# A change to a kernel

A Trainium2 kernel in raw Bass. Each change is traced through the code before it is run; then its result is given, and at the end why.

## The inputs

From the reference program:

~~~python
D_MODEL = 1024
BATCH = 1
SEQ = 256
DEPTH = 2
N_HEADS = 16
N_KV_HEADS = 4
HEAD_DIM = D_MODEL // N_HEADS
GROUP = N_HEADS // N_KV_HEADS
QKV_DIM = (N_HEADS + 2 * N_KV_HEADS) * HEAD_DIM
ROT_DIM = HEAD_DIM // 4
ROPE_THETA = 500000.0
MOBA_BLOCK = 256
MOBA_TOPK = 3
MOBA_QCHUNK = 16
SWA_WINDOW = 128
D_FF = 3584
N_EXPERTS = 8
TOP_K = 2
PLE_DIM = 256
LN_EPS = 1e-5
N_EVEN = (DEPTH + 1) // 2
N_ODD = DEPTH // 2
DN_HEADS = 4
DN_HEAD_DIM = 128
DN_WIDTH = DN_HEADS * DN_HEAD_DIM
DN_CONV = 4
DN_CHUNK = 64
SWA_HEADS = 8
SWA_HEAD_DIM = 64
SWA_WIDTH = SWA_HEADS * SWA_HEAD_DIM
DILATED_CONFIGS = ((128, 1), (512, 4), (2048, 16))
ATTN_BLOCK = 128
ROPE_DIM = SWA_HEAD_DIM // 4
D_MIX = DN_WIDTH + SWA_WIDTH
IN_SPLITS = (3 * DN_WIDTH, DN_WIDTH, DN_HEADS, DN_HEADS, SWA_WIDTH, SWA_WIDTH, SWA_WIDTH)
IN_WIDTH = sum(IN_SPLITS)
D_FF_2 = 2816
FFN_CONV = 3
NORM_EPS = 1e-6
_drawn_inputs = setup_inputs
def setup_inputs(seed=0):
    out = dict(first_inputs(seed))
    for name, value in second_inputs(seed + 1).items():
        if name != "x":
            out[name + "_2"] = value
    return out
def setup_inputs(seed=0):
    import zlib
    import numpy as np
    out = dict(_drawn_inputs(seed))
    spreads = {}
    factors = {'sinks': 5.671, 'post_ffn_norm_2': 3.32}
    for name, (base, spread) in spreads.items():
        noise = np.random.default_rng([zlib.crc32(name.encode()), seed]).standard_normal(out[name].shape)
        drawn = base * np.exp(spread * noise) if base else spread * noise
        out[name] = __import__('jax').numpy.asarray(drawn.astype(out[name].dtype))
    for name, factor in factors.items():
        out[name] = (out[name] * factor).astype(out[name].dtype)
    return out
~~~

## The kernel

This version passes the check below. Parts that the changes do not touch are left out, as marked.

~~~python
from contextlib import ExitStack
import numpy as np
import concourse.bass as bass
from concourse import mybir
F32R = mybir.dt.float32r
F32 = mybir.dt.float32
I32 = mybir.dt.int32
ALU = mybir.AluOpType
ACT = mybir.ActivationFunctionType
AXX = mybir.AxisListType.X
P = 128
S = 256
# ... lines 13 to 19 left out
NE = 8
# ... lines 21 to 27 stand in the diff
ALPHA = float((2.0 * 2) ** 0.25)
# ... lines 29 to 34 left out
VSLOTS = 2
PUT_AT, GET_AT = 12, 20
PIECES = ((0, 0, 1), (0, 1, 2), (0, 2, 3), (0, 3, 4), (1, 4, 6), (1, 6, 8))
# ... lines 38 to 82 left out
    at, cols, n = {}, [], 0
    for name, a in parts.items():
        a = np.asarray(a, dtype=np.float32)
        at[name] = (n, a.shape[1])
        n += a.shape[1]
        cols.append(a)
    return np.ascontiguousarray(np.concatenate(cols, axis=1)), at
class Plan:
    def __init__(self):
        self.value, self.per, self.in_loop, self.opens, self.counted = {}, {}, set(), {}, False
class Events:
    def __init__(self, nc, ctx, plan, tag):
        self.nc, self.ctx, self.plan, self.tag = nc, ctx, plan, tag
        self.turn, self.marked, self.seen = None, None, 0
# ... lines 97 to 102 left out
        self.events, self.turn = events, turn
    def __enter__(self):
        self.events.turn, self.events.marked = self.turn, {}
    def __exit__(self, *_):
        ev = self.events
        for event, n in ev.marked.items():
            ev.plan.per[event.name] = n
            event.n += (NE - 1) * n
        ev.turn = ev.marked = None
class Event:
    counts = False
    def __init__(self, events, name, step):
        self.ev, self.name, self.step, self.n = events, events.tag + name, step, 0
        self.sem = events.ctx.enter_context(events.nc.semaphore(self.name)) if step else None
# ... lines 117 to 119 left out
    def mark(self, *key):
        self.n += self.step or 1
        if self.ev.marked is not None:
            self.ev.marked[self] = self.ev.marked.get(self, 0) + (self.step or 1)
            self.ev.plan.in_loop.add((self.name, key))
        self.ev.plan.value[self.name, key] = self.n
        return self.sem, self.step
    def at(self, *key):
        value = self.ev.plan.value
        v = value[self.name, key] if self.ev.plan.counted else value.get((self.name, key), 1)
        if self.counts:
            self.ev.seen = max(self.ev.seen, v + (self.ev.turn is None and (self.name, key) in self.ev.plan.in_loop)
                               * (NE - 1) * self.ev.plan.per.get(self.name, 0))
        if self.ev.turn is not None:
            return self.sem, v + self._turns()
        if (self.name, key) in self.ev.plan.in_loop:
            v += (NE - 1) * self.ev.plan.per.get(self.name, 0)
        return self.sem, v
    def last(self):
        return self.sem, self.n + self._turns()
    def first(self):
# ... lines 141 to 143 left out
class Free(Event):
# ... lines 145 to 153 left out
    def mark(self, *key):
        use = 1
        for before, n in self.ev.plan.opens.get(self.name, ()):
            if before < self.ev.seen:
                use = max(use, n)
        self.ev.plan.value[self.name, key] = use
        if self.ev.marked is not None:
            self.ev.plan.in_loop.add((self.name, key))
        return self.sem, 1
def build_program(nc, A, plan, debug=None):
    cst_np, cst_at = constants()
    NC = cst_np.shape[1]
# ... lines 166 to 174 stand in the diff
        x_both = sb("xT", [P, 2, KC, S], F32R)
        xT = [x_both[:, part, :, :] for part in range(2)]
        aT = [sb(f"aT_{part}", [P, KC, S], F32R) for part in ("hi", "lo")]
        hT = [a[:, 0:4, :].rearrange("p (i m) n -> p i m n", m=2) for a in aT]
        hTe = [a[:, 4:8, :].rearrange("p (i m) n -> p i (m n)", m=2) for a in aT]
# ... lines 180 to 185 stand in the diff
        ARENA = 10240
        arena = sb("arena", [P, ARENA])
# ... lines 188 to 206 left out
        dn = carve(0, [("cv", (12, S)), ("z", (NT, 512)), ("gB", (N_DN, P)), ("bB", (N_DN, P)),
                       ("gam", (N_DN, P)), ("kb", (DN_H, S)), ("DT", (N_DN, P)), ("Xl", (N_DN, P))])
# ... lines 209 to 226 left out
        ffn = carve(0, [("sg", (2, 2, S)), ("cbg", (2, 2, S)), ("cbv", (2, 2, S)), ("gg", (2, 2, S)), ("h", (2, 2, S)),
                        ("sum", (2, 2, S)), ("cor", (2, 2, S))])
        moe = carve(0, [("sel", (NT, P)), ("lgT", (S,)), ("more", (NT, NE, NE)), ("even", (NT, NE, NE)), ("sg", (2, 512)),
                        ("h", (2, 512)), ("ye", (DM,)), ("xt", (DM,)), ("y", (2, NT, DM))])
# ... lines 231 to 281 left out
        wr_s = [sb(f"wr_{part}", [P, KC, NE], F32R) for part in ("hi", "lo")]
# ... lines 283 to 292 left out
            E.groups = Groups(ev, "groups", 1)
# ... lines 294 to 301 left out
        M = events("")
        V = events("ovf_")
        for event in V.free + [V.groups]:
            event.n = 1
        ev = M.ev
        x_ready = ev.new("x_ready")
# ... lines 308 to 310 left out
        vec_used = ev.new("vec_used")
        mask_in = ev.new("mask_loaded", 16)
        first_x = [ev.new(f"x_turned_loaded{n}", 16) for n in range(len(PIECES))]
        first_w = [ev.new(f"first_units_loaded{n}", 16) for n in range(len(PIECES) + 1)]
        first_hi, first_lo, zeros_ready = ev.new("first_units_high"), ev.new("first_units_low"), ev.new("zeros_ready")
# ... lines 316 to 322 left out
        filled, xg_put, xt_in = ev.new("rows_filled", 16), ev.new("xg_scattered", 16), ev.new("xt_loaded", 16)
        low_in, high_in = ev.new("low_rows_in", 16), [ev.new(f"high_rows_in{t}", 16) for t in range(NT)]
        low_scaled, low_added = ev.new("low_scaled"), ev.new("low_added")
        angles, angles_done = ev.new("angles"), ev.new("angles_done")
# ... lines 327 to 332 stand in the diff
        wo_halves = [("wo", t, nb, 2 * nb + t, (nb, t)) for nb in range(2) for t in range(NT)]
        y_halves = [("y", t, nb, 2 * t + nb, (t, nb)) for t in range(NT) for nb in range(2)]
        def stream_order():
            for L in range(4):
                if L < 2:
                    yield from [(("qkv", L, i), "wu_qkv", (L, i)) for i in (4, 5, 0, 1, 2, 3)]
                    yield from [(("wo", L, i), "wu_o", (L, i)) for i in (0, 2, 1, 3)]
                else:
                    yield from [(("in", L, i), "wu_in", (L - 2, i)) for i in (6, 7, 2, 3, 0, 1, 4, 5, *range(8, 14))]
                    yield from [(("wo", L, i), "wu_out", (L - 2, i)) for i in (0, 2, 1, 3)]
                if L == 1:
                    yield (("experts",), None, None)
                else:
                    n = FFN_STEPS[L]
                    gu, dw, pre = ("wu_ffn_gu", "wu_ffn_d", ()) if L == 0 else ("wu_up", "wu_down", (L - 2,))
                    for s in range(n):
                        yield (("gu", L, s, 0), gu, pre + (s, 0))
                        yield (("gu", L, s, 1), gu, pre + (s, 1))
                        if 0 < s < n - 2:
                            yield (("dn", L, s - 1), dw, pre + (s - 1,))
                    for s in range(n - 3, n):
                        yield (("dn", L, s), dw, pre + (s,))
                if L < 2:
                    yield from [(("pg", L, i), "wu_pg", (L, i)) for i in range(3)]
                    yield (("pp", L), "wu_pp", (L,))
                    yield (("pg", L, 3), "wu_pg", (L, 3))
        def expert_order():
# ... lines 360 to 368 left out
                    out += down(f - 1)
# ... lines 370 to 376 stand in the diff
                expert_base = n
# ... lines 378 to 381 left out
        whole = {unit_at["pp", L] for L in range(2)}
        last_read = plan.value.setdefault("last_read", {})
# ... lines 384 to 408 stand in the diff
            if E is M and expert_base <= i < after:
                i = expert_base + (i - expert_base) % TURN
# ... lines 411 to 441 stand in the diff
        def _(sp):
            def overflow_loads():
                sp.wait_ge(*flag_done.at())
                r = sp.value_load(flag_i[0:1, 0:1], min_val=0, max_val=1)
# ... lines 446 to 478 stand in the diff
                        with ev.loop(e):
                            for j, (ekey, earr, eidx) in enumerate(EXPERT):
                                i = expert_base + j
                                if j == PUT_AT:
                                    sp.wait_ge(*M.dve.at("moe", "zeroed"))
                                    sp.wait_ge(*turn_before(M.free[1], "moe", "ye", 1))
                                    sp.dma_start(yg_before[e, 0:P, :], moe["ye"]).then_inc(*M.put.mark("before"))
                                if j == GET_AT:
# ... lines 487 to 498 stand in the diff
                    for t in range(NT):
                        sp.wait_ge(*high_in[t].at(t))
                i = unit_at[key]
                if i < 3:
# ... lines 503 to 515 stand in the diff
            sp.wait_ge(*stored.last())
        @block.gpsimd
        def _(gp):
            def load(*loads):
                for dst, src, key in loads:
                    gp.dma_start(dst, src).then_inc(*params.mark())
                for dst, src, key in loads:
                    plan.value[params.name, key] = params.n
            def load_vec(v):
                s = v % VSLOTS
                if v >= VSLOTS:
                    old = v - VSLOTS
                    if old >= 8:
                        gp.wait_ge(*x_ready.at(2, "mix" if old == 8 else "ffn", 1))
                    elif old % 2 == 0:
                        gp.wait_ge(*vec_used.at(old))
                    else:
                        gp.wait_ge(*x_ready.at(old // 4, "mix" if old % 4 == 1 else "ffn", 1))
                gp.dma_start(vec[:, s, :], A["vecs"][v]).then_inc(*vecs[s].mark())
# ... lines 535 to 568 left out
            def collect():
                gp.wait_ge(*y_rows_ready.at())
                gp.wait_ge(*M.put.at("before"))
                gp.wait_ge(*flag_done.at())
                r = gp.value_load(flag_i[0:1, 0:1], min_val=0, max_val=1)
                with gp.If(r > 0):
                    gp.wait_ge(*V.put.at("own"))
                for t in range(NT):
                    fetch(0, t, low_in)
                gp.wait_ge(*low_in.last())
                gp.wait_ge(*M.act.at("scaled"))
                for t in range(NT):
                    y = moe["y"][:, 0, t, :]
                    nc.gpsimd.tensor_scalar(y, y, wlo[:, t:t + 1], None, ALU.mult).then_inc(*low_scaled.mark(t))
# ... lines 583 to 596 stand in the diff
                    load_vec(4)
                    load_vec(5)
# ... lines 599 to 602 left out
            for L in (2, 3):
                gp.wait_ge(*inverse.at(L, LEVELS - 1, "LT", 1))
                load_mask(2)
                gp.wait_ge(*M.free[1].at("sc", L, 7))
# ... lines 607 to 619 left out
        def _(pe):
# ... lines 621 to 625 left out
            def turn_tile(stage, t, ready, scaled=False):
                pe.wait_ge(*ready(t))
                for g in range(2):
                    o = open_bank(M, turn_bank(stage, t, g))
                    for c in range(4):
                        dst, src = o[:, c * P:(c + 1) * P], X[:, t, (4 * g + c) * P:(4 * g + c + 1) * P]
# ... lines 632 to 650 left out
            def mm3(o, l, r, first, last, lone=True, lcols=slice(None), rcols=slice(None)):
                for n, (i, j) in enumerate(((0, 0), (0, 1), (1, 0))):
                    mm = nc.tensor.matmul(o, l[i], r[j], start=(first and n == 0), stop=(last and n == 2),
                                          skip_group_check=not lone)
                return mm
# ... lines 656 to 667 left out
            def first_parts():
                for n, (i, a, b) in enumerate(PIECES):
                    key = ("qkv", 0, 4 + i)
                    pe.wait_ge(*xs_ready.at("first", n))
                    pe.wait_ge(*(M.lo.at("unit", i) if n in LAST_PIECE else first_lo.at(n)))
                    for t in range(NT):
# ... lines 674 to 680 stand in the diff
                            mm.then_inc(*M.groups.mark(*last))
                    if n in LAST_PIECE:
                        released(M, unit_at[key], *last)
            def third_part(t):
                key = ("qkv", 0, 0)
                o = open_bank(M, t)
                if t == 0:
                    pe.wait_ge(*first_lo.at(len(PIECES)))
                for kc in range(4):
# ... lines 690 to 696 stand in the diff
# ... lines 697 to 905 left out
                            tile_ready((1, "mix"), t, (kc // 4,))
# ... lines 907 to 915 left out
                nc.tensor.matmul(o[:, 0:NE], C("before"), memb[:, 0, :], start=True, stop=True)
                nc.tensor.matmul(o[:, NE:2 * NE], ones, memb[:, 0, :], start=True, stop=False)
                nc.tensor.matmul(o[:, NE:2 * NE], C("before"), memb[:, 1, :], start=False, stop=True)
# ... lines 919 to 1066 left out
                    of_level(0, "X", t, t, lambda dst, i: nc.tensor.transpose(dst, dn["LT"][:, i, :], ident))
# ... lines 1068 to 1074 left out
                        of_level(n, "X", t, t, lambda dst, i: nc.tensor.matmul(dst, dn["LT"][:, i, :], dn["D"][:, i, :], start=True, stop=True))
# ... lines 1076 to 1178 left out
            for L in range(2):
# ... lines 1180 to 1183 left out
                turn_tile((L, "mix"), 0, lambda t: x_ready.at(L, "mix", t))
                keep_warm(WARM_LN, 6)
                turn_tile((L, "mix"), 1, lambda t: x_ready.at(L, "mix", t))
                if L == 0:
                    dense_ffn(0)
                else:
# ... lines 1190 to 1197 left out
                    with pe.If(r > 0):
                        with pe.Fori(0, NE) as e:
                            with V.ev.loop(e):
                                experts(V, "ovf", 0)
# ... lines 1202 to 1209 stand in the diff
                    turn_tile((L, which), t, lambda t: prenorm.at(L, which, t), True)
# ... lines 1211 to 1226 left out
        def _(ac):
            def wait_self(E=M):
                ac.wait_ge(*E.act.last())
            def walk(*key):
                ahead(M, split_hi, ac, key)
            def copy_T(stage, L, t):
                for g in range(2):
                    b = turn_bank(stage, t, g)
                    if L < 2:
                        ac.wait_ge(*M.groups.at("tx", stage, t, g))
                        src = bank[b][:, :].rearrange("p (c n) -> p c n", n=P)
                    else:
                        ac.wait_ge(*M.free[b].at("xT", stage, t, g))
                        src = turned_in[:, 2 * t + g, :, :]
# ... lines 1241 to 1252 left out
            def exps(L, p):
# ... lines 1254 to 1258 left out
                for e in range(2):
                    for q, (a, b, at) in enumerate(TILES):
                        cols = slice(at, at + b - a + (L == 1))
# ... lines 1262 to 1264 left out
            def turned(L, p):
                for e in range(2):
# ... lines 1267 to 1269 left out
                    nc.scalar.copy(att["pt"][:, e, :], bank[6 + e][:, 0:384]).then_inc(*M.free[6 + e].mark("pt", L, 2 * p + e))
            def heads_out(L, p, out0):
                ac.wait_ge(*M.groups.at("pv", L, p))
                nc.scalar.copy(aT[0][:, out0 + p, :], bank[2 + p % 2][:, 0:S]).then_inc(*M.act.mark("aT", L, p))
# ... lines 1274 to 1281 stand in the diff
                block(0, 0)
# ... lines 1283 to 1412 left out
                def walk(*key):
                    ahead(E, split_hi, ac, key, base)
# ... lines 1415 to 1454 left out
            def delta(L):
# ... lines 1456 to 1544 left out
                nc.scalar.copy(dn["state"].rearrange("p a b -> p (a b)"), bank[5][:, :]).then_inc(*M.free[5].mark("state", L))
# ... lines 1546 to 1552 left out
                nc.scalar.activation(spare, C("rms_eps"), ACT.Exp)
# ... lines 1554 to 1560 stand in the diff
                nc.scalar.copy(xT[0][:, a:b, :], Rf.rearrange("p (c n) -> p c n", n=S)[:, a:b, :]).then_inc(*M.act.mark("xT", "first", n))
                if n in LAST_PIECE:
# ... lines 1563 to 1576 stand in the diff
            ac.wait_ge(*angles.at("cos"))
            nc.scalar.activation(cos1, ang, ACT.Sin).then_inc(*angles_done.mark("cos"))
            ac.wait_ge(*params.at("sinks"))
            for L in range(2):
# ... lines 1581 to 1584 left out
                want_root()
# ... lines 1586 to 1597 stand in the diff
                    dense_act(0)
# ... lines 1599 to 1602 left out
                    norm_root(L, "ffn", 1)
# ... lines 1604 to 1611 stand in the diff
                        ac.wait_ge(*x_ready.at(L, "mix", t))
                        ins = nc.scalar.activation(R[:, t, :], X[:, t, :], ACT.Copy, scale=ALPHA)
                    ins.then_inc(*M.act.mark("scaled"))
# ... lines 1615 to 1624 left out
                    with ac.If(r > 0):
                        with ac.Fori(0, NE) as e:
# ... lines 1627 to 1636 stand in the diff
                    copy_T((L, "ffn"), L, 0)
                    norm_root(L, "ffn", 1)
                    copy_T((L, "ffn"), L, 1)
                def sigmoid(nb, t):
# ... lines 1641 to 1646 stand in the diff
                walk("pg", L, 1)
# ... lines 1648 to 1693 left out
        def _(ve):
# ... lines 1695 to 1702 left out
            def walk(*key):
                ahead(M, split_lo, ve, key)
            def rest_T(stage, L, t, parts=range(2)):
                for g in parts:
                    b = turn_bank(stage, t, g)
                    ve.wait_ge(*M.groups.at("tx", stage, t, g))
                    ve.wait_ge(*M.act.at("xT", stage, t, g))
                    cols = slice(t * P, (t + 1) * P)
                    hi = xT[0][:, 4 * g:4 * g + 4, cols].bitcast(F32)
                    dst = xT[1][:, 4 * g:4 * g + 4, cols]
                    if L < 2:
                        V_.tensor_tensor(dst, bank[b][:, :].rearrange("p (c n) -> p c n", n=P), hi, ALU.subtract) \
                            .then_inc(*M.free[b].mark("xT", stage, t, g))
                    else:
                        V_.tensor_tensor(dst, turned_in[:, 2 * t + g, :, :], hi, ALU.subtract) \
                            .then_inc(*xs_ready.mark(stage, t, g))
# ... lines 1719 to 1722 left out
            def rope(L, blocks, h0, h1, cos, sin, tiles=range(NT)):
                n_h = h1 - h0
                for t in tiles:
# ... lines 1726 to 1737 left out
                    last = V_.tensor_tensor(x2, tm[2], tm[3], ALU.add)
# ... lines 1739 to 1769 left out
            def heads_rest(L, p, out0):
                ve.wait_ge(*M.groups.at("pv", L, p))
                ve.wait_ge(*M.act.at("aT", L, p))
# ... lines 1773 to 1780 stand in the diff
                rope(L, (("qkv", 0, 0),), 0, 8, cos1, sin1)
                walk("qkv", L, 1)
# ... lines 1783 to 1880 left out
                    V_.tensor_tensor(ffn["sum"][:, half, m, :], bank[b][:, 0:S], ffn["cor"][:, half, m, :], ALU.add) \
# ... lines 1882 to 1968 left out
                chain(V_.tensor_tensor(slot8, ranks, C("base").unsqueeze(1).to_broadcast([P, NT, NE]), ALU.add))
# ... lines 1970 to 2004 left out
                def walk(*key):
                    ahead(E, split_lo, ve, key, base)
# ... lines 2007 to 2225 left out
            for n, (i, a, b) in enumerate(PIECES):
                cols = slice(a % 4 * 512, (b - 1) % 4 * 512 + 512)
                ve.wait_ge(*M.act.at("xT", "first", n))
# ... lines 2229 to 2244 stand in the diff
            for t in range(NT):
# ... lines 2246 to 2265 left out
            for L in range(2):
# ... lines 2267 to 2271 left out
                def take(t, nb, name, b):
                    ve.wait_ge(*M.groups.at(name, L, *((nb, t) if name == "wo" else (t, nb))))
# ... lines 2274 to 2280 left out
                if L == 0:
                    ve.wait_ge(*params.at("X"))
# ... lines 2283 to 2308 stand in the diff
                    rest_x(M, "moe", "first")
                    for i in range(1, SPLIT):
# ... lines 2311 to 2315 left out
                    ve.wait_ge(*M.free[1].at("moe", "ye", 1))
                    ve.wait_ge(*flag_done.at())
                    r = ve.value_load(flag_i[0:1, 0:1], min_val=0, max_val=1)
                    with ve.If(r > 0):
                        for n, event in enumerate(V.free + [V.groups]):
                            V_.memset(tick[:, n:n + 1], 0.0).then_inc(event.sem, 1)
                        with ve.Fori(0, NE) as e:
                            with V.ev.loop(e):
                                experts(V, "ovf", 0, e, 1)
# ... lines 2325 to 2331 stand in the diff
                        ve.wait_ge(*low_added.at(t))
                        cols = slice(nb * 512, (nb + 1) * 512)
                        chain(V_.scalar_tensor_tensor(R[:, t, cols], moe["y"][:, 1, t, cols], whi[:, t:t + 1], R[:, t, cols],
                                                      ALU.mult, ALU.add))
                    norm_tile(L, "ffn", 4 * L + 2, 0, take_rows)
# ... lines 2337 to 2339 left out
                    tile_normed(L, "ffn", 4 * L + 2, 1)
                    rest_T((L, "ffn"), L, 1)
                def gated_by(nb, t):
                    ve.wait_ge(*M.free[2 * nb + t].at("pg", L, nb, t))
# ... lines 2344 to 2349 left out
                    if nb:
# ... lines 2351 to 2356 stand in the diff
                walk("pg", L, 1)
# ... lines 2358 to 2363 left out
            def enter_mix(L):
# ... lines 2365 to 2368 left out
                rest_T((L, "mix"), L, 1)
            for L in range(2, 4):
# ... lines 2371 to 2392 stand in the diff
                n = FFN_STEPS[L]
                post_tile(L, "ffn", 5 + 2 * L, 0, y_halves)
# ... lines 2395 to 2397 left out
                if L == 2:
                    pre_turned(3, "in", 0)
                    rest_T((3, "in"), 3, 0, (0,))
# ... lines 2401 to 2410 stand in the diff
    def np32(name):
# ... lines 2412 to 2444 left out
    for L in range(2):
        rowsv += [np32("ln_mix_g")[L], np32("ln_mix_b")[L], np32("ln_ffn_g")[L], np32("ln_ffn_b")[L]]
    for L in range(2):
# ... lines 2448 to 2455 left out
    for name, src in (("wu_eg", "w_exp_gate"), ("wu_eu", "w_exp_up")):
# ... lines 2457 to 2477 left out
    plan = Plan()
# ... lines 2479 to 2487 left out
        plan.counted = True
# ... lines 2489 to 2492 left out
~~~

## The check

Each version is built for the chip and then run in the instruction-level simulator with its race detector on. The run must end, and the outputs must be finite and agree with the reference within bounds. A version can fail by a data race, a semaphore race, a deadlock, NaN or inf, wrong values, a read of memory that it has not written, or a refusal by the build. The simulator fills memory that was never written with NaN and refuses most reads of bytes that still belong to an earlier tile.

## Change 1, to the kernel above

~~~diff
--- before.py
+++ after.py
@@ -21,7 +21,10 @@
 UNIT = 2048
 WARM_START, WARM_LN, WARM_RMS = 4, 4, 4
 RAW = 6
+RAW_OUT = 4
+RAW_OVF = 3
 SPLIT = 3
+DEEP = 4
 NEG = -1.0e30
 ROW = 386
 TILES = ((0, P, 0), (P, 3 * P, P + 1))
@@ -166,9 +169,9 @@
     with ExitStack() as ctx:
         def sb(name, shape, dt=F32):
             return ctx.enter_context(nc.sbuf_tensor(name, shape, dt))
-        raw = sb("raw", [P, RAW, UNIT])
-        w_hi = sb("w_hi", [P, SPLIT, UNIT], F32R)
-        w_lo = sb("w_lo", [P, SPLIT, UNIT], F32R)
+        raw_out = sb("raw", [P, RAW_OUT, UNIT])
+        w_hi = sb("w_hi", [P, DEEP, UNIT], F32R)
+        w_lo = sb("w_lo", [P, DEEP, UNIT], F32R)
         cst = sb("cst", [P, NC])
         X = sb("X", [P, NT, DM])
         R = sb("R", [P, NT, DM])
@@ -180,6 +183,9 @@
         xe = [a[:, 0:4, :].rearrange("p c n -> p (c n)").rearrange("p (c n) -> p c n", n=P) for a in xT]
         msk = sb("msk", [P, 1024])
         vec = sb("vec", [P, VSLOTS, DM])
+        raw = [raw_out[:, s, :] for s in range(RAW_OUT)] + [a[:, :, :].rearrange("p a b -> p (a b)") for a in (vec, X)]
+        high = [w_hi[:, s, :] for s in range(DEEP)]
+        low = [w_lo[:, s, :] for s in range(DEEP)]
         small = sb("small", [P, 704])
         pos_i = sb("pos_i", [P, NT], I32)
         flag_i = sb("flag_i", [P, 1], I32)
@@ -327,6 +333,8 @@
         squares, decay, inverse, gated = ev.new("squares"), ev.new("decay"), ev.new("inverse"), ev.new("gated")
         def turn_bank(stage, t, g):
             return (4 if stage[1] == "mix" else 0) + 2 * t + g
+        def at_once(event, *key):
+            return event.sem, plan.value.get((event.name, key), 1)
         def turn_before(event, *key):
             sem, v = event.at(*key)
             return sem, v - plan.per.get(event.name, 0)
@@ -370,7 +378,7 @@
             return out + down(EXP_STEPS - 1)
         EXPERT = expert_order()
         TURN = len(EXPERT)
-        assert TURN % RAW == 0 and TURN % SPLIT == 0
+        assert TURN % RAW == 0 and TURN % SPLIT == 0 and TURN % RAW_OVF == 0
         unit_at, n = {}, 0
         for key, arr, idx in stream_order():
             if key == ("experts",):
@@ -384,25 +392,57 @@
         after = expert_base + NE * TURN
         def split_no(i):
             return i - sum(1 for w in whole if w < i)
-        def place(i):
-            return split_no(i) % SPLIT
+        def place(i, E=M):
+            if E is V:
+                return i % SPLIT
+            if i < expert_base:
+                return (split_no(i) - split_no(expert_base)) % DEEP
+            if i < after + SPLIT:
+                return (i - expert_base) % SPLIT
+            return (split_no(i) - split_no(after)) % DEEP
+        def raw_slot(i, E=M):
+            if E is V:
+                return i % RAW_OVF
+            if i < expert_base:
+                return i % RAW_OUT
+            k = (i - expert_base) % RAW if i < after else i - after
+            return (expert_base + k) % RAW_OUT if k < RAW_OUT or i >= after else k
+        def loads_of(i):
+            if i < expert_base:
+                return i // RAW_OUT + 1
+            s = raw_slot(i)
+            first = len(range(s, expert_base, RAW_OUT)) if s < RAW_OUT else 0
+            if i < after:
+                return first + (i - expert_base) // RAW + 1
+            return first + NE * TURN // RAW + (i - after) // RAW_OUT + 1
+        split_units = [i for i in range(n) if i not in whole]
+        def before_in_place(i):
+            if expert_base + SPLIT <= i < after + SPLIT:
+                return i - SPLIT
+            if i < expert_base + SPLIT:
+                no = split_no(i) - DEEP
+            elif split_no(i) == split_no(after) + SPLIT:
+                no = split_no(expert_base) - 1
+            else:
+                return split_units[split_units.index(i) - DEEP]
+            return split_units[no] if no >= 0 else -1
         def key_of(i):
             if i >= after and i - after < SPLIT:
                 return expert_base + TURN + i - after
             return i
         def wait_loaded(E, eng, i):
-            slot, n = i % RAW, 16 * (i // RAW + 1)
+            slot, n = raw_slot(i, E), 16 * (i // RAW_OVF + 1 if E is V else loads_of(i))
             if E.ev.turn is not None:
-                n = n + E.ev.turn * (16 * TURN // RAW)
+                n = n + E.ev.turn * (16 * TURN // (RAW_OVF if E is V else RAW))
             eng.wait_ge(E.loaded[slot].sem, n)
-            return raw[:, slot, :]
+            return raw[slot]
         def index(key, base=None):
             return unit_at[key] if base is None else base + order.index(key)
         order = [k for k, _, _ in EXPERT]
         def unit(E, pe, key, base=None):
             i = index(key, base)
             pe.wait_ge(*E.lo.at("unit", key_of(i)))
-            return w_hi[:, place(i), :], w_lo[:, place(i), :]
+            return high[place(i, E)], low[place(i, E)]
         def released(E, i, *key):
             last_read[E.ev.tag, i] = key
         def reader(E, i):
@@ -411,31 +451,29 @@
             return E.groups.at(*last_read.get((E.ev.tag, i), ("none",)))
         def split_hi(E, ac, i):
             src = wait_loaded(E, ac, i)
-            back = i - SPLIT - (1 if any(i - SPLIT <= w < i for w in whole) else 0)
+            back = before_in_place(i)
             if E is V and i < SPLIT:
                 ac.wait_ge(E.groups.sem, 1 + E.ev.turn * plan.per.get("ovf_groups", 0))
+            elif E is V:
+                ac.wait_ge(*reader(E, i - SPLIT))
             elif back >= 0:
                 ac.wait_ge(*reader(E, back))
-            nc.scalar.copy(w_hi[:, place(i), :], src).then_inc(*E.hi.mark("unit", i))
+            nc.scalar.copy(high[place(i, E)], src).then_inc(*E.hi.mark("unit", i))
         def split_lo(E, ve, i):
             ve.wait_ge(*E.hi.at("unit", i))
-            nc.vector.tensor_tensor(w_lo[:, place(i), :], raw[:, i % RAW, :], w_hi[:, place(i), :].bitcast(F32), ALU.subtract) \
+            at = place(i, E)
+            nc.vector.tensor_tensor(low[at], raw[raw_slot(i, E)], high[at].bitcast(F32), ALU.subtract) \
                 .then_inc(*E.lo.mark("unit", i))
         def ahead(E, split, eng, key, base=None):
             i = index(key, base)
             if i in whole and E is M:
                 return
-            j = i + SPLIT
-            if E is V and j >= TURN:
-                return
-            if E is M and base is None and i < expert_base <= j:
-                return
-            if E is M:
-                j += sum(1 for w in whole if i < w <= j)
-                if j in whole:
-                    j += 1
-            if j < n_units:
-                split(E, eng, j)
+            if base is None:
+                no = split_units.index(i) + DEEP
+                if no < len(split_units) and not i < expert_base <= split_units[no]:
+                    split(E, eng, split_units[no])
+            elif E is M or i + SPLIT < TURN:
+                split(E, eng, i + SPLIT)
         n_units = n
         block = ctx.enter_context(nc.Block())
         @block.sync
@@ -446,33 +484,33 @@
                 with sp.If(r > 0):
                     sp.wait_ge(*M.put.at("last"))
                     sp.dma_start(yg_own[0, P:S, :], moe["ye"]).then_inc(*V.put.mark("first"))
-                    for i in range(after, after + RAW):
+                    for i in range(after, after + RAW_OUT):
                         wait_loaded(M, sp, i)
                     with sp.Fori(0, NE) as e:
                         with V.ev.loop(e):
                             sp.wait_ge(V.groups.sem, e * plan.per.get("ovf_groups", 0) + 1)
                             for j, (ekey, earr, eidx) in enumerate(EXPERT):
-                                if j >= RAW:
-                                    sp.wait_ge(*V.lo.at("unit", j - RAW))
-                                sp.dma_start(raw[:, j % RAW, :], A[earr][e, eidx[0], eidx[1]]) \
-                                    .then_inc(*V.loaded[j % RAW].mark())
+                                if j >= RAW_OVF:
+                                    sp.wait_ge(*V.lo.at("unit", j - RAW_OVF))
+                                sp.dma_start(raw[j % RAW_OVF], A[earr][e, eidx[0], eidx[1]]) \
+                                    .then_inc(*V.loaded[j % RAW_OVF].mark())
                             sp.wait_ge(*V.free[1].at("ovf", "ye", 1))
                             sp.dma_start(yg_own[e, P:S, :], moe["ye"]).then_inc(*V.put.mark("own"))
-                    for i, (arr, idx) in zip(range(after, after + RAW), again):
-                        sp.dma_start(raw[:, i % RAW, :], A[arr][idx] if len(idx) > 1 else A[arr][idx[0]]) \
-                            .then_inc(*V.loaded[i % RAW].mark("again"))
+                    for i, (arr, idx) in zip(range(after, after + RAW_OUT), again):
+                        sp.dma_start(raw[raw_slot(i)], A[arr][idx] if len(idx) > 1 else A[arr][idx[0]]) \
+                            .then_inc(*V.loaded[raw_slot(i)].mark("again"))
                     sp.wait_ge(*V.lo.at("again", SPLIT - 1))
-            again = [(arr, idx) for key, arr, idx in stream_order() if arr and after <= unit_at[key] < after + RAW]
+            again = [(arr, idx) for key, arr, idx in stream_order() if arr and after <= unit_at[key] < after + RAW_OUT]
             def load_first():
                 for n, (i, a, b) in enumerate(PIECES):
                     cols = slice(a % 4 * 512, (b - 1) % 4 * 512 + 512)
                     sp.dma_start(Rf[:, a * S:b * S], A["xT"][:, a:b, :].rearrange("p c n -> p (c n)")).then_inc(*first_x[n].mark())
                     if n > 1:
-                        sp.dma_start(raw[:, i, cols], A["wu_qkv"][0, 4 + i][:, cols]) \
+                        sp.dma_start(raw[i][:, cols], A["wu_qkv"][0, 4 + i][:, cols]) \
                             .then_inc(*(M.loaded[i] if n in LAST_PIECE else first_w[n]).mark())
                 half = UNIT // 2
-                sp.dma_start(raw[:, 2, 0:half], A["wu_qkv"][0, 0][:, 0:half]).then_inc(*first_w[-1].mark())
-                sp.dma_start(raw[:, 2, half:UNIT], A["wu_qkv"][0, 0][:, half:UNIT]).then_inc(*M.loaded[2].mark())
+                sp.dma_start(raw[2][:, 0:half], A["wu_qkv"][0, 0][:, 0:half]).then_inc(*first_w[-1].mark())
+                sp.dma_start(raw[2][:, half:UNIT], A["wu_qkv"][0, 0][:, half:UNIT]).then_inc(*M.loaded[2].mark())
             for key, arr, idx in stream_order():
                 if key == ("experts",):
                     with sp.Fori(0, NE) as e:
@@ -487,12 +525,20 @@
                                     sp.wait_ge(*xg_put.at("all"))
                                     sp.wait_ge(*turn_before(M.groups, "moe", "next", "ga", 1))
                                     sp.dma_start(moe["xt"], xg_next[e, 0:P, :]).then_inc(*xt_in.mark("next"))
+                                if j < RAW_OUT:
+                                    sp.wait_ge(*at_once(M.lo, "unit", expert_base - RAW_OUT + j))
+                                if j == RAW_OUT:
+                                    sp.wait_ge(*x_ready.at(1, "mix", 1))
+                                if j == RAW_OUT + 1:
+                                    sp.wait_ge(*xg_put.at("all"))
+                                    sp.wait_ge(*at_once(M.act, "scaled"))
+                                    sp.wait_ge(*at_once(M.groups, "moe", "first", "ga", 1))
                                 sem, v = M.lo.at("unit", expert_base + (j - RAW) % TURN)
                                 sp.wait_ge(sem, v - plan.per.get("lo_ready", 0) if j < RAW else v)
-                                sp.dma_start(raw[:, i % RAW, :], A[earr][e, eidx[0], eidx[1]]) \
-                                    .then_inc(*M.loaded[i % RAW].mark())
+                                sp.dma_start(raw[raw_slot(i)], A[earr][e, eidx[0], eidx[1]]) \
+                                    .then_inc(*M.loaded[raw_slot(i)].mark())
                     continue
-                if unit_at[key] == after + RAW:
+                if unit_at[key] == after + RAW_OUT:
                     sp.wait_ge(*M.free[1].at("moe", "ye", 1))
                     sp.dma_start(yg[NE * S:NE * S + P, :], moe["ye"]).then_inc(*M.put.mark("last"))
                     overflow_loads()
@@ -503,13 +549,13 @@
                     if i == 0:
                         load_first()
                     continue
-                if i >= RAW:
-                    old = i - RAW
+                if i >= RAW_OUT:
+                    old = i - RAW_OUT
                     if expert_base <= old < after:
-                        old = expert_base + (old - expert_base) % TURN
+                        old = expert_base + TURN - RAW + i - after
                     sp.wait_ge(*(reader(M, old) if old in whole else M.lo.at("unit", key_of(old))))
                 src = A[arr][idx] if len(idx) > 1 else A[arr][idx[0]]
-                sp.dma_start(raw[:, i % RAW, :], src).then_inc(*M.loaded[i % RAW].mark())
+                sp.dma_start(raw[raw_slot(i)], src).then_inc(*M.loaded[raw_slot(i)].mark())
             for t in range(NT):
                 sp.wait_ge(*x_ready.at(3, "ffn", t))
                 sp.dma_start(A["out"][t * P:(t + 1) * P, :], X[:, t, :]).then_inc(*stored.mark(t))
@@ -583,14 +629,18 @@
                 for t in range(NT):
                     gp.wait_ge(*low_scaled.at(t))
                     nc.gpsimd.tensor_tensor(R[:, t, :], R[:, t, :], moe["y"][:, 0, t, :], ALU.add).then_inc(*low_added.mark(t))
+                gp.wait_ge(*M.lo.at("unit", expert_base + TURN - 1))
+                load_vec(6)
+                load_vec(7)
                 gp.wait_ge(*M.put.at("last"))
                 for t in range(NT):
                     fetch(1, t, high_in[t])
             for L in range(2):
                 gp.wait_ge(*M.free[1].at("sc", L, 15))
                 load_mask(1 if L == 0 else 3)
-                load_vec(4 * L + 2)
-                load_vec(4 * L + 3)
+                if L == 0:
+                    load_vec(2)
+                    load_vec(3)
                 gp.wait_ge(*params.last())
                 load((pT, A["pT"][L], ("pT", L)))
                 if L == 0:
@@ -674,7 +724,7 @@
                         o = open_bank(M, 4 + t) if n == 0 else bank[4 + t]
                         for kc in range(a, b):
                             cols = slice((kc % 4) * 512, (kc % 4 + 1) * 512)
-                            mm = mm3(o[:, :], [x[:, kc, t * P:(t + 1) * P] for x in xT], [w_hi[:, i, cols], w_lo[:, i, cols]],
+                            mm = mm3(o[:, :], [x[:, kc, t * P:(t + 1) * P] for x in xT], [high[place(i)][:, cols], low[place(i)][:, cols]],
                                      kc == 0, kc == KC - 1)
                         last = ("qkv", 0, 2, t) if i else ("unit",) + key
                         if n in LAST_PIECE and (i or t):
@@ -690,7 +740,7 @@
                     if kc == 2:
                         unit(M, pe, key)
                     cols = slice(kc * 512, (kc + 1) * 512)
-                    mm = mm3(o[:, :], [x[:, kc, t * P:(t + 1) * P] for x in xT], [w_hi[:, 2, cols], w_lo[:, 2, cols]], kc == 0, False)
+                    mm = mm3(o[:, :], [x[:, kc, t * P:(t + 1) * P] for x in xT], [high[place(2)][:, cols], low[place(2)][:, cols]], kc == 0, False)
                 if t:
                     mm.then_inc(*M.groups.mark("unit", *key))
                     released(M, unit_at[key], "unit", *key)
@@ -1202,8 +1252,8 @@
                         for h in range(2):
                             pe.wait_ge(*V.free[h].at("ovf", "ye", h))
                         pe.wait_ge(*V.lo.at("again", SPLIT - 1))
-                        for i in range(after, after + RAW):
-                            pe.wait_ge(*V.loaded[i % RAW].at("again"))
+                        for i in range(after, after + RAW_OUT):
+                            pe.wait_ge(*V.loaded[raw_slot(i)].at("again"))
                 embedding_gate(L)
             for L in range(2, 4):
                 def enter(which, t):
@@ -1274,8 +1324,7 @@
             def mixer(L):
                 def block(n, b0, tiles=range(NT)):
                     block_out("qkv", L, n, b0, att["qn"][:, :, n * 512:(n + 1) * 512], DH ** -0.5 if n < 2 else 1.0, tiles)
-                if L:
-                    walk("qkv", L, 4)
+                walk("qkv", L, 4)
                 block(2, 4)
                 walk("qkv", L, 5)
                 walk("qkv", L, 0)
@@ -1554,7 +1603,7 @@
             M.ev.seen = V.ev.seen = 0
             for n, (i, a, b) in enumerate(PIECES[:2]):
                 cols = slice(a * 512, b * 512)
-                ac.dma_start(raw[:, i, cols], A["wu_qkv"][0, 4 + i][:, cols]).then_inc(*first_w[n].mark())
+                ac.dma_start(raw[i][:, cols], A["wu_qkv"][0, 4 + i][:, cols]).then_inc(*first_w[n].mark())
             for n, (i, a, b) in enumerate(PIECES):
                 cols = slice(a % 4 * 512, (b - 1) % 4 * 512 + 512)
                 ac.wait_ge(*first_x[n].at())
@@ -1563,14 +1612,14 @@
                     wait_loaded(M, ac, i)
                 else:
                     ac.wait_ge(*first_w[n].at())
-                nc.scalar.copy(w_hi[:, i, cols], raw[:, i, cols]) \
+                nc.scalar.copy(high[place(i)][:, cols], raw[i][:, cols]) \
                     .then_inc(*(M.hi.mark("unit", i) if n in LAST_PIECE else first_hi.mark(n)))
             half = UNIT // 2
             ac.wait_ge(*first_w[-1].at())
-            nc.scalar.copy(w_hi[:, 2, 0:half], raw[:, 2, 0:half]).then_inc(*first_hi.mark(len(PIECES)))
+            nc.scalar.copy(high[place(2)][:, 0:half], raw[2][:, 0:half]).then_inc(*first_hi.mark(len(PIECES)))
             wait_loaded(M, ac, 2)
-            nc.scalar.copy(w_hi[:, 2, half:UNIT], raw[:, 2, half:UNIT]).then_inc(*M.hi.mark("unit", 2))
-            walk("qkv", 0, 4)
+            nc.scalar.copy(high[place(2)][:, half:UNIT], raw[2][:, half:UNIT]).then_inc(*M.hi.mark("unit", 2))
+            split_hi(M, ac, 3)
             ac.wait_ge(*consts.at())
             ac.wait_ge(*angles.at("sin"))
             nc.scalar.activation(sin1, red, ACT.Sin).then_inc(*angles_done.mark("sin"))
@@ -1586,12 +1635,18 @@
                 if L == 1:
                     ac.wait_ge(*params.at("wr"))
                     nc.scalar.copy(wr_s[0][:, :, :], wr[:, :, :]).then_inc(*M.act.mark("wr"))
-                walk("wo", L, 0)
-                walk("wo", L, 2)
+                if L == 0:
+                    walk("wo", L, 0)
+                    walk("wo", L, 2)
+                else:
+                    for i in range(2):
+                        split_hi(M, ac, expert_base + i)
                 norm_root(L, "mix", 0)
-                walk("wo", L, 1)
+                if L == 0:
+                    walk("wo", L, 1)
                 copy_T((L, "mix"), L, 0)
-                walk("wo", L, 3)
+                if L == 0:
+                    walk("wo", L, 3)
                 norm_root(L, "mix", 1)
                 copy_T((L, "mix"), L, 1)
                 if L == 0:
@@ -1604,8 +1659,6 @@
                     copy_T((L, "ffn"), L, 0)
                     copy_T((L, "ffn"), L, 1)
                 else:
-                    for i in range(2):
-                        split_hi(M, ac, expert_base + i)
                     ac.wait_ge(*M.groups.at("router"))
                     nc.scalar.copy(moe["lgT"][0:NE, :], bank[0][0:NE, 0:S]).then_inc(*M.free[0].mark("router"))
                     for t in range(NT):
@@ -1627,10 +1680,10 @@
                             with V.ev.loop(e):
                                 experts(V, "ovf", 0)
                         ac.wait_ge(*V.groups.at("ovf", "dn", EXP_STEPS - 1))
-                        for i in range(after, after + RAW):
-                            ac.wait_ge(*V.loaded[i % RAW].at("again"))
+                        for i in range(after, after + RAW_OUT):
+                            ac.wait_ge(*V.loaded[raw_slot(i)].at("again"))
                         for i in range(SPLIT):
-                            nc.scalar.copy(w_hi[:, place(after + i), :], raw[:, (after + i) % RAW, :]) \
+                            nc.scalar.copy(high[place(after + i)], raw[raw_slot(after + i)]) \
                                 .then_inc(*V.hi.mark("again", i))
                     want_root()
                     norm_root(L, "ffn", 0)
@@ -1641,6 +1694,8 @@
                     ac.wait_ge(*M.groups.at("pg", L, nb, t))
                     nc.scalar.activation(att["sg"][:, 2 * nb + t, :], bank[2 * nb + t][:, :], ACT.Sigmoid) \
                         .then_inc(*M.free[2 * nb + t].mark("pg", L, nb, t))
+                if L == 1:
+                    split_hi(M, ac, unit_at["pg", 1, 3])
                 sigmoid(0, 0)
                 walk("pg", L, 0)
                 sigmoid(0, 1)
@@ -1773,8 +1828,7 @@
                 V_.tensor_tensor(aT[1][:, out0 + p, :], bank[2 + p % 2][:, 0:S], aT[0][:, out0 + p, :].bitcast(F32), ALU.subtract) \
                     .then_inc(*M.free[2 + p % 2].mark("pv", L, p))
             def mixer(L):
-                if L:
-                    walk("qkv", L, 4)
+                walk("qkv", L, 4)
                 rope(L, (("qkv", 2, 4),), NHEAD, NHEAD + 4, cos1, sin1)
                 walk("qkv", L, 5)
                 walk("qkv", L, 0)
@@ -2229,16 +2283,16 @@
                 V_.tensor_tensor(xT[1][:, a:b, :], Rf.rearrange("p (c n) -> p c n", n=S)[:, a:b, :],
                                  xT[0][:, a:b, :].bitcast(F32), ALU.subtract).then_inc(*xs_ready.mark("first", n))
                 ve.wait_ge(*(M.hi.at("unit", i) if n in LAST_PIECE else first_hi.at(n)))
-                V_.tensor_tensor(w_lo[:, i, cols], raw[:, i, cols], w_hi[:, i, cols].bitcast(F32), ALU.subtract) \
+                V_.tensor_tensor(low[place(i)][:, cols], raw[i][:, cols], high[place(i)][:, cols].bitcast(F32), ALU.subtract) \
                     .then_inc(*(M.lo.mark("unit", i) if n in LAST_PIECE else first_lo.mark(n)))
             half = UNIT // 2
             ve.wait_ge(*first_hi.at(len(PIECES)))
-            V_.tensor_tensor(w_lo[:, 2, 0:half], raw[:, 2, 0:half], w_hi[:, 2, 0:half].bitcast(F32), ALU.subtract) \
+            V_.tensor_tensor(low[place(2)][:, 0:half], raw[2][:, 0:half], high[place(2)][:, 0:half].bitcast(F32), ALU.subtract) \
                 .then_inc(*first_lo.mark(len(PIECES)))
             ve.wait_ge(*M.hi.at("unit", 2))
-            V_.tensor_tensor(w_lo[:, 2, half:UNIT], raw[:, 2, half:UNIT], w_hi[:, 2, half:UNIT].bitcast(F32), ALU.subtract) \
+            V_.tensor_tensor(low[place(2)][:, half:UNIT], raw[2][:, half:UNIT], high[place(2)][:, half:UNIT].bitcast(F32), ALU.subtract) \
                 .then_inc(*M.lo.mark("unit", 2))
-            walk("qkv", 0, 4)
+            split_lo(M, ve, 3)
             ve.wait_ge(*consts.at())
             ve.wait_ge(*params.at("pos"))
             chain(V_.tensor_copy(pos_f, pos_i[:, :]))
@@ -2283,26 +2337,28 @@
                 if L == 1:
                     ve.wait_ge(*M.act.at("wr"))
                     V_.tensor_tensor(wr_s[1][:, :, :], wr[:, :, :], wr_s[0][:, :, :].bitcast(F32), ALU.subtract).then_inc(*wsmall.mark("wr"))
-                walk("wo", L, 0)
+                if L == 0:
+                    walk("wo", L, 0)
+                else:
+                    split_lo(M, ve, expert_base)
                 half_stats(0, 0, take_wo)
-                walk("wo", L, 2)
                 half_stats(0, 1, take_wo)
                 tile_normed(L, "mix", 4 * L, 0)
                 norm_tile(L, "mix", 4 * L, 1, take_wo)
                 for t in range(NT):
                     rest_T((L, "mix"), L, t)
-                walk("wo", L, 1)
-                walk("wo", L, 3)
                 if L == 0:
+                    walk("wo", L, 2)
+                    walk("wo", L, 1)
+                    walk("wo", L, 3)
                     dense_dve(0)
                     for t in range(NT):
                         norm_tile(L, "ffn", 4 * L + 2, t, take_y)
                     rest_T((L, "ffn"), L, 0)
+                    rest_T((L, "ffn"), L, 1)
                     walk("dn", 0, FFN_STEPS[0] - 2)
-                    rest_T((L, "ffn"), L, 1)
                     walk("dn", 0, FFN_STEPS[0] - 1)
                 else:
-                    split_lo(M, ve, expert_base)
                     route()
                     select(M, "moe", "first", 0, 0)
                     rows_and_gates()
@@ -2325,7 +2381,7 @@
                         for i in range(SPLIT):
                             u = after + i
                             ve.wait_ge(*V.hi.at("again", i))
-                            V_.tensor_tensor(w_lo[:, place(u), :], raw[:, u % RAW, :], w_hi[:, place(u), :].bitcast(F32), ALU.subtract) \
+                            V_.tensor_tensor(low[place(u)], raw[raw_slot(u)], high[place(u)].bitcast(F32), ALU.subtract) \
                                 .then_inc(*V.lo.mark("again", i))
                     def take_rows(t, nb):
                         ve.wait_ge(*high_in[t].at(t))
@@ -2351,6 +2407,8 @@
                         ins.then_inc(*x_ready.mark(L, "ple", t))
                     else:
                         step(ins)
+                if L == 1:
+                    split_lo(M, ve, unit_at["pg", 1, 3])
                 gated_by(0, 0)
                 walk("pg", L, 0)
                 gated_by(0, 1)
@@ -2371,22 +2429,22 @@
                 if L == 2:
                     pre_turned(L, "in", 0)
                     rest_T((L, "in"), L, 0)
-                    walk("pg", 1, 2)
                     pre_scale(L, "in", "in", 1)
                     pre_turned(L, "in", 1)
                     rest_T((L, "in"), L, 1)
                     ve.wait_ge(*M.act.at("wba"))
                     V_.tensor_tensor(wba_s[:, :, :, 8:16], wba[:, :, :, :], wba_s[:, :, :, 0:8].bitcast(F32), ALU.subtract) \
                         .then_inc(*wsmall.mark("wba"))
+                    walk("pg", 1, 2)
                     walk("pg", 1, 3)
                 delta(L)
                 local_attention(L)
                 walk("wo", L, 0)
                 post_tile(L, "mix", 4 + 2 * L, 0, wo_halves)
-                walk("wo", L, 2)
                 pre_scale(L, "mix", "pre", 0)
                 post_tile(L, "mix", 4 + 2 * L, 1, wo_halves)
                 enter_mix(L)
+                walk("wo", L, 2)
                 walk("wo", L, 1)
                 walk("wo", L, 3)
                 dense_dve(L)
@@ -2401,10 +2459,10 @@
                 post_residual(L, "ffn", 1, y_halves)
                 if L == 2:
                     rest_T((3, "in"), 3, 0, (1,))
-                    walk("dn", L, n - 2)
                     pre_scale(3, "in", "in", 1)
                     pre_turned(3, "in", 1)
                     rest_T((3, "in"), 3, 1)
+                    walk("dn", L, n - 2)
                     walk("dn", L, n - 1)
 _OUT = (S, DM)
 def layout(a):
~~~

### Trace

1. Hunks in order.
 - Constants `RAW_OUT = 4`, `RAW_OVF = 3`, `DEEP = 4`. `raw` shrinks to 4 slots; `w_hi`/`w_lo` grow to 4. List `raw` gains `vec` as slot 4 and `X` as slot 5.
 - `at_once`, a new assert, new `place`, `raw_slot`, `loads_of`, `before_in_place`.
 - `wait_loaded`, `unit`, `split_hi`, `split_lo`, `ahead` use them.
 - Sync: overflow loads over 3 slots, reload of 4 units, first loads, new waits at j < 4, 4 and 5, new `old` formula.
 - GpSimd: vectors 6 and 7 load in `collect`.
 - PE, Act and Vector: list indexing, moved walks, explicit splits of unit 3, of the first experts and of `pg 1 3`.

2. Space and shape. `raw` goes from 6 to 4 slots of 8192 bytes, minus 16 KiB. Each split buffer adds 8 KiB, plus 16 KiB, so the sum is unchanged. `vec` is 2 x 1024 and `X` is NT x 1024 = 2048 F32 words, exactly one `UNIT`. All operands stay in SBUF with the same dtypes.

3. Numbers before the experts. With 14 steps in layer 0 (3584 / 256), layer 0 has 6+4+42+5 = 57 units and layer 1 adds 10, so `expert_base` = 67 and `split_no` = 66. Places: unit 0 is (0-66)%4 = 2, unit 1 is 3, unit 2 is 0, unit 3 is 1. `first_parts` and `third_part` take the same `place(i)`. Unit 4 goes to place 2; `before_in_place(4)` is unit 0, whose PE reader is awaited. Its load waits for `lo` of unit 0, in raw slot 0. These agree.

4. Is a split skipped or done twice? Unit 3 is split explicitly. `walk("qkv", 0, 4)` then gives unit 4 and later walks go on. In layer 1 the qkv walks reach unit 66 (62 + 4). The `wo` walks would cross `expert_base` and do nothing, so their removal loses no split. The experts start at 67 with Act splitting 67 and 68, Vector 67, then 68 and 69 from `range(1, SPLIT)`. Act's third split lies in omitted lines, unchanged.

5. Places at the boundary. Units 63 to 66 sit in 0, 1, 2, 3. Unit 67 takes 0 behind 63, 68 takes 1 behind 64, 69 takes 2 behind 65, and 70 is behind 67. At the end, `after`..`after+2` keep places 0..2. `after+3` is `pp`, whole. `after+4` has split number `split_no(after)+3`, place 3, behind unit 66. The explicit `split_hi(M, ac, unit_at["pg", 1, 3])` does it, and `split_lo` follows. `walk("pg", 1, 0)` then takes the next one. Nothing missing.

6. Raw slots. 67%4 = 3, so k = 0..5 use 3, 0, 1, 2, 4, 5. The counts: `first` loads, one per six units, and `16*TURN//RAW` per turn. In turn 7 the lookahead expects first + 8*TURN/6 + 1, the same as `loads_of(after + k)`. Both slot formulas name (67+k)%4 for the units behind the loop. For i = after+k, `old` is expert unit TURN-6+k, the slot's last user; `at` adds seven turns.

7. At e = 0 the old wait at j names `lo` six units back, too early for four slots. `at_once(M.lo, "unit", expert_base - RAW_OUT + j)` names 63..66, the true previous users. It is a constant, satisfied in later turns, where `lo` of six units back governs. Closed.

8. Slot 4 over `vec`. The first load waits `x_ready.at(1, "mix", 1)`, the end of the last norm that uses vectors 4 and 5. Vectors 6 and 7 wait for `M.lo.at("unit", expert_base + TURN - 1)`, which outside the loop is turn 7. `lo` of that unit follows all earlier `lo` on Vector, each behind its `hi`. So no split still reads slot 4. The overflow path uses slots 0..3 only.

9. Slot 5 over `X`. Readers: PE transposes, the scatter by `xg`, the scaling into `R`, the first gather. The load at j = 5 waits `xg_put.at("all")`, `act` "scaled" (marked on the last copy, in-order Act) and groups ("moe","first","ga",1), later than the transposes on PE. The Trainium skill says that matmuls complete in program order. Vector's later write of `X` comes after its own `lo` of the last slot-5 unit. The mark of "first ga" is in omitted lines.

10. Does the early wait deadlock? Until X is free, units k = 0..4 are loaded, and routing needs only splits 0..2 at most. Routing, scatter and scaling do not ask for k = 5. The put at 12 and get at 20 are later. No cycle.

11. Four raw slots elsewhere. A split of u+4 waits for `lo` of u, done at the walk of u-4. So Vector's delayed walks (`wo` 2, `dn` n-2, `pg` 1 2) do not hold Act. Behind `pp`, `walk("pg", L, 2)` splits a unit whose raw slot is the one `pp` held, so it waits for PE to read `pp`. PE reads it before `pg` 0; the exact bank dependencies are in omitted lines. Nothing printed makes that read depend on Act's later steps.

12. Overflow. V uses places i%3, raw i%3 and 16*(i//3+1) with 16*TURN//3 per turn; TURN%3 is asserted. Before it, four loads are awaited; afterwards four are reloaded and three resplit. Place 3 is not yet filled. Where the overflow tokens come from is omitted: Sync loads no `xt` there. If they are gathered from `X`, slot 5 has replaced it; this matters only when an expert has more than 128 of 256 tokens, twice the mean of 64. No printed line settles that.

13. Vector's `walk("dn", 0, ...)` moves past `rest_T` but stays before the gate, so `pg` 2 and 3 have their low parts before PE needs them. Act and Vector keep the same unit order.

14. Weighing: slots, counts and places agree on all boundaries. The riskiest access is the weight load into `X`, closed by `at_once(M.groups, "moe", "first", "ga", 1)` with the scatter and scaling waits. What remains is the unseen overflow source and the `pp` wait. The forecast is a pass.

Verdict before the run: it passes the check (chance of passing: 75 in 100).

### Result

The version failed with a data race.

~~~text
RaceCondition: Single-core race (core 0)
WRITE(arena) without proper synchronization with prior op READ(arena) which is PE instruction #2082, but this WRITE is only synchronized with PE instructions through #2078. The current op is SDMA packets on SWDGE queue 0 (qPoolDynamic) engines 0,1,2,3,4,5,6,7,8,9,10,11,12,13,14,15 (#36 on engine 0).
Prior Instruction I-3529 :  PE Matmult wait:S[free7]>=32 out=[dt.float32@bank7_set:[[512, 128], [1, 128]]] in=[dt.float32@cst_set:[[890, 128], [1, 128]], dt.float32@arena_set+9734:[[10240, 128], [1, 128]]] start_tensor_calc=True stop_tensor_calc=True is_transpose=True tile_size=(128, 128) tile_position=(0, 0) 
Current Instruction I-987 :  PL DMACopy wait:S[params_loaded]>=112 out=[dt.float32@arena_set+9728:[[10240, 128], [1, 512]]] in=[dt.float32@in_pT_set+65536:[[512, 128], [1, 512]]] queue=qPoolDynamic mode=Copy oob_is_err=True cce_op=AluOpType.bypass single_packet=False ant_dge_precooked=False  update:S[params_loaded]+=16
~~~

## Trying a fix

The SWDGE copy I-987 writes `pT` at `arena` words 9728 to 10239 while PE transpose I-3529, #2082, still reads words 9734 to 9861. The source offset 65536 is layer 1's `pT`. The copy is ordered only after PE #2078: `M.free[1].at("sc", L, 15)` and `params.last()` cover the scores and parameter loads, not the last probability transposes. Before the change, `load_vec(7)` stood in front of this load and, with `old` = 5, waited for `x_ready.at(1, "mix", 1)`, which follows all of layer 1's attention. The new `if L == 0:` removed that wait with the two vector loads. Layer 0 keeps its wait through `load_vec(3)`. Layer 1 needs the wait back before `pT`, without the vector loads; there it also orders everything GpSimd does next.

~~~diff
--- before.py
+++ after.py
@@ -642,4 +642,6 @@
                     load_vec(2)
                     load_vec(3)
+                else:
+                    gp.wait_ge(*x_ready.at(1, "mix", 1))
                 gp.wait_ge(*params.last())
                 load((pT, A["pT"][L], ("pT", L)))
~~~

Vector reaches `x_ready` (1, "mix", 1) after the `wo` results, hence after the attention transposes, so the `pT` write is ordered behind them. The old kernel waited for the same event at the same place, so likely no cycle is added, and no count or space total moves. Vectors 6 and 7 still load late. The run stopped before the expert loop, so a fault in the reuse of `vec` and `X` could still show. A pass is likelier than not. Chance of passing: 78 in 100.

The patched version passed the check.

The run confirms that layer 1's `pT` load is ordered behind the transposes; it was not run on a chip. The patch cures the fault and keeps the late vector loads; the wait holds back that load and everything GpSimd does after it, as the wait inside `load_vec(7)` did before the change. "The run stopped before the expert loop" is not shown: Sync's first expert loads wait only for `lo` of units 63 to 66. That the transposes are of probabilities is a guess at left-out lines.

## Why change 1 failed

The rule, from the message: a DMA write needs synchronization with an earlier PE read of the same bytes. Before the change the waits inside `load_vec`, meant for `vec`, also held the `pT` load behind layer 1's attention. The Trainium skill's architecture overview calls unsynchronized concurrent access to the same memory a real hazard, so a chip could transpose `pT` bytes instead (not run).

The trace in hindsight. Step 8 saw vectors 6 and 7 only at their new place and asked whether slot 4 was free. No step examined the place they left, the hunk with `if L == 0:` before `gp.wait_ge(*params.last())`. It was taken for granted that a moved load carries away only protection for its own destination. Step 14 is therefore false where it says that only the overflow source and the `pp` wait remained, and its forecast of a pass was wrong.

With the two loads gone, `M.free[1].at("sc", L, 15)` is the only printed attention wait in front of the load. It covers the release of a score bank, while `turned` shows that banks 6 and 7 are separate work, copied out to `att["pt"]`.

The slots, places and counts recounted in steps 5, 6 and 7 hold. Step 12 left the overflow source open; the message does not bear on it, and the patched version passed with the same lines there.

To carry over. When a change moves a load whose helper waits on semaphores, list those waits and check every later instruction on the old queue, above all DMA writes into reused memory, for an order it got only through them.
